# A change to a kernel

A Trainium2 kernel in Tile for eight cores. Each change is traced through the code before it is run; then its result is given, and at the end why.

## The inputs

From the reference program:

~~~python
D_MODEL = 4096
BATCH = 1
SEQ = 256
DEPTH = 1
POOL_WINDOWS = (2, 4, 8, 16)
POOL_GROUPS = 4
POOL_WIDTH = D_MODEL // 2
POOL_GROUP_DIM = POOL_WIDTH // POOL_GROUPS
HEAD_DIM = 128
N_Q_HEADS = D_MODEL // 256
N_KV_HEADS = N_Q_HEADS // 4
GQA_GROUP = N_Q_HEADS // N_KV_HEADS
NSA_WIDTH = N_Q_HEADS * HEAD_DIM
KV_WIDTH = N_KV_HEADS * HEAD_DIM
N_NSA_BRANCHES = 3
CMP_BLOCK = 32
CMP_STRIDE = 16
SLC_BLOCK = 64
SLC_TOPK = 16
WINDOW = 512
Q_BLOCK = 128
N_MERGE = 2
IN_WIDTHS = (POOL_WIDTH, POOL_WIDTH, NSA_WIDTH, NSA_WIDTH, KV_WIDTH, KV_WIDTH, KV_WIDTH, KV_WIDTH, KV_WIDTH, KV_WIDTH, N_NSA_BRANCHES * N_Q_HEADS, N_MERGE * D_MODEL)
IN_WIDTH = 2 * POOL_WIDTH + 2 * NSA_WIDTH + 6 * KV_WIDTH + N_NSA_BRANCHES * N_Q_HEADS + N_MERGE * D_MODEL
EPS = 1e-6
NEG_INF = -1e30
FORCED_SCORE = 1e6
kernel_name = 'hybrid_pool_nsa_gated_trunk'
_drawn_inputs = setup_float32
def setup_float32(seed: int = 0) -> dict:
    key = jax.random.key(0)
    ks = jax.random.split(key, 16)
    def nrm(k, shape, s):
        return jax.random.normal(k, shape, jnp.float32) * s
    return {
        'x': nrm(ks[0], (BATCH, SEQ, D_MODEL), 1.0),
        'norm_g': 1.0 + nrm(ks[1], (DEPTH, D_MODEL), 0.02),
        'w_in': nrm(ks[2], (DEPTH, D_MODEL, IN_WIDTH), D_MODEL ** -0.5),
        'merge_bias': nrm(ks[3], (DEPTH, N_MERGE, D_MODEL), 0.01),
        'pool_w': nrm(ks[4], (DEPTH, POOL_GROUPS, POOL_GROUP_DIM, POOL_GROUP_DIM), POOL_GROUP_DIM ** -0.5),
        'pool_scale': 1.0 + nrm(ks[5], (DEPTH, POOL_WIDTH), 0.1),
        'q_norm_g': 1.0 + nrm(ks[6], (DEPTH, HEAD_DIM), 0.02),
        'k_norm_g': 1.0 + nrm(ks[7], (DEPTH, N_NSA_BRANCHES, HEAD_DIM), 0.02),
        'cmp_pe': nrm(ks[8], (DEPTH, 2, CMP_BLOCK, HEAD_DIM), 0.1),
        'cmp_w1': nrm(ks[9], (DEPTH, 2, CMP_BLOCK * HEAD_DIM, HEAD_DIM), (CMP_BLOCK * HEAD_DIM) ** -0.5),
        'cmp_b1': nrm(ks[10], (DEPTH, 2, HEAD_DIM), 0.01),
        'cmp_w2': nrm(ks[11], (DEPTH, 2, HEAD_DIM, HEAD_DIM), HEAD_DIM ** -0.5),
        'w_pool_up': nrm(ks[12], (DEPTH, POOL_WIDTH, D_MODEL), POOL_WIDTH ** -0.5),
        'w_nsa_up': nrm(ks[13], (DEPTH, NSA_WIDTH, D_MODEL), NSA_WIDTH ** -0.5),
        'w_out': nrm(ks[14], (DEPTH, D_MODEL, D_MODEL), D_MODEL ** -0.5),
    }
def setup_float32(seed=0):
    import zlib
    import numpy as np
    out = dict(_drawn_inputs(seed))
    spreads = {}
    factors = {'norm_g': 6.14,
     'merge_bias': 36.201,
     'q_norm_g': 8.0,
     'k_norm_g': 8.0,
     'cmp_pe': 6.917,
     'cmp_b1': 27.772}
    for name, (base, spread) in spreads.items():
        noise = np.random.default_rng([zlib.crc32(name.encode()), seed]).standard_normal(out[name].shape)
        drawn = base * np.exp(spread * noise) if base else spread * noise
        out[name] = jnp.asarray(drawn.astype(out[name].dtype))
    for name, factor in factors.items():
        out[name] = (out[name] * factor).astype(out[name].dtype)
    return out
def setup_inputs():
    return {k: jnp.asarray(v).astype(jnp.bfloat16) for k, v in setup_float32(0).items()}
~~~

## The kernel

This version passes the check below. Parts that the changes do not touch are left out, as marked.

~~~python
from contextlib import ExitStack
import ml_dtypes
import numpy as np
from concourse import bass, mybir
from concourse.masks import make_identity
F32 = mybir.dt.float32
F16 = mybir.dt.float16
ENG = mybir.EngineType
BF = mybir.dt.bfloat16
ALU = mybir.AluOpType
ACTF = mybir.ActivationFunctionType
AX = mybir.AxisListType
EPS = 1e-6
NEG = -1e30
T = 256
KT = 32
C_PU, C_PZ, C_Q, C_NZ, C_KV, C_G, C_M = 0, 2048, 4096, 6144, 8192, 11264, 11312
FA, FP = 3, 5
POOLF0 = 4 * FA * 128
def input_shard_spec():
# ... lines 21 to 41 stand in the diff
            lo = max(t + 1 - w, 0)
            for s in range(lo, t + 1):
                a[g, s % 128, s // 128, t] += 1.0 / (t + 1 - lo)
            a[g, t % 128, t // 128, t] -= 1.0
    return f, a.reshape(4, 128, 512).astype(ml_dtypes.bfloat16)
def kernel(tc, ins, outs):
    nc = tc.nc
    x = ins["x"][0]
    w_in = ins["w_in"][0]
# ... lines 51 to 55 left out
    cf_d = nc.inline_tensor(cf, name="cf")
    ca_d = nc.inline_tensor(ca, name="ca")
    with ExitStack() as es:
        P = es.enter_context(tc.sbuf_pool(name="main", bufs=1))
        xgT = P.tile([128, KT, T], BF, name="xgT")
        every = P.tile([128, 8, 4, T], BF, name="every")
        everyp = P.tile([128, 8, 4, T], BF, name="everyp")
        mine = P.tile([128, 4, T], BF, name="mine")
# ... lines 64 to 78 left out
        gvec = P.tile([32, 128], BF, name="gvec")
        gT = P.tile([128, 32], F32, name="gT")
        vecs = P.tile([128, 128], BF, name="vecs")
        vT = P.tile([128, 128], F32, name="vT")
        ident = P.tile([128, 128], BF, name="ident")
        identf = P.tile([128, 128], F32, name="identf")
        identh = P.tile([128, 128], F16, name="identh")
        warmf = P.tile([128, 1], F32, name="warmf")
        ss = P.tile([128, 2, 5], F32, name="ss")
        rstd = P.tile([128, 2], F32, name="rstd")
# ... lines 89 to 94 stand in the diff
        mhalf = P.tile([128, 16], F32, name="mhalf")
        nc.vector.memset(mhalf[:], -0.5)
        nc.vector.memset(kcmine[:], 0.0)
        nc.vector.memset(vecs[:], 0.0)
        warm = xres[:, 0, :]
        nc.vector.memset(warm, 0.0)
        ones = P.tile([128, 1], BF, name="ones")
        nc.vector.memset(ones[:], 1.0)
        W = es.enter_context(tc.sbuf_pool(name="w", bufs=11))
        xc = []
        for i in range(1):
            xw = W.tile([128, 4096], BF, name="wt", tag="wt")
            xc += [xw[:, j * 1024:(j + 1) * 1024].rearrange("p (t c) -> p t c", t=2) for j in range(4)]
        def xload(c, eng=None):
            (eng or nc.sync).dma_start(out=xc[c], in_=x[:, c * 512:(c + 1) * 512].rearrange("(t p) c -> p t c", p=128))
        nc.scalar.dma_start(out=gvec[:], in_=ins["norm_g"][0, :].rearrange("(k p) -> k p", p=128))
        make_identity(nc, ident[:])
        nc.vector.tensor_copy(identf[:], ident[:])
        nc.vector.tensor_copy(identh[:], ident[:])
# ... lines 114 to 125 stand in the diff
            s_o = cc.sems[3:6] + cc.sems[12:14]
# ... lines 127 to 164 stand in the diff
                                return
# ... lines 166 to 309 stand in the diff
                        for k0, nk in chunks(32, ncol):
                            if parts is None:
                                wv = wload(src, k0 * 128, src_c, ncol, nk)
                            else:
                                wv = wtile()[:, :nk * ncol].rearrange("p (k c) -> p k c", k=nk)
                                for i, c0 in enumerate(parts):
                                    nc.sync.dma_start(out=wv[:, :, i * 128:(i + 1) * 128], in_=rows(src, k0 * 128, nk, c0, 128))
                            for k in range(nk):
                                mm_t(acc, wv[:, k, :], k0 + k, nb)
                                yield 1
                        for i in range(nb):
                            post(i, half_of(acc, i))
                    sz = S.tile([128, 4, T], F32, name="sz")
                    def post_z(i, ps):
# ... lines 324 to 328 left out
                    def mgroups():
                        for m in range(2):
                            def post_m(i, ps, m=m):
                                ms = TMP.tile([128, T], F32, name="ms_", tag="zs")
# ... lines 333 to 356 left out
                        return hid
                    def w12():
                        w1 = wtile()[:].rearrange("p (l c) -> p l c", l=16)
                        nc.sync.dma_start(out=w1, in_=ins["cmp_w1"][0, ci].rearrange("(l p i) c -> p l (i c)", p=128, i=2))
                        w2 = S.tile([128, 128], BF, name="w2")
                        nc.sync.dma_start(out=w2[:], in_=ins["cmp_w2"][0, ci])
                        return w1, w2
                    kg = S.tile([128, 3], F32, name="kg")
# ... lines 365 to 376 stand in the diff
                            wv = wtile()[:, :nk * 652].rearrange("p (k c) -> p k c", k=nk)
                            nc.sync.dma_start(out=wv[:, :, 0:640], in_=rows(w_in, k0 * 128, nk, h * 640 + C_KV + 512, 640))
                            nc.gpsimd.tensor_copy(wv[:, :, 640:652], gw[:, k0:k0 + nk, :])
                            wkv += [wv[:, k, :] for k in range(nk)]
                        def kvgroup():
                            for kt in range(KT):
                                for t in range(2):
                                    for i, (c0, n) in enumerate(((0, 384), (384, 268))):
                                        nc.tensor.matmul(akv[i][t][:, 0:n], lhsT=xgT[:, kt, t * 128:(t + 1) * 128], rhs=wkv[kt][:, c0:c0 + n], start=(kt == 0), stop=(kt == 31))
                                yield 1
# ... lines 387 to 420 stand in the diff
                        ksq = S.tile([128, 5, 2], F32, name="ksq")
                        for t in range(2):
                            for i, n in ((0, 3), (1, 2)):
                                ksb = TMP.tile([128, 2, T], F32, name="ksb", tag="sb1")[:].rearrange("p a b -> p (a b)")[:, 0:n * 128]
                                nc.scalar.activation(ksb, akv[i][t][:, 0:n * 128], ACTF.Square)
                                nc.vector.tensor_reduce(out=ksq[:, 3 * i:3 * i + n, t], in_=ksb.rearrange("p (u d) -> p u d", d=128), axis=AX.X, op=ALU.add)
                        for t in range(2):
                            nc.scalar.activation(gt[:, t, :, :].rearrange("p a b -> p (a b)"), akv[1][t][:, 256:268], ACTF.Tanh, scale=rh[:, t:t + 1])
                        nc.vector.tensor_scalar(out=gt[:], in0=gt[:], scalar1=0.5, scalar2=0.5, op0=ALU.mult, op1=ALU.add)
                        kn = S.tile([128, 5, 2], F32, name="kn")
# ... lines 431 to 437 stand in the diff
                            dst = [kvself[:, t:t + 1, :] if u == 4 else kvmine[t][:, bass.ds(((h + u) % 4) * 2, 1), :] for t in range(2)]
                            nc.scalar.activation(dst[0], kvp(u, 0).rearrange("p (o f) -> p o f", o=1), ACTF.Copy, scale=ck[:, u, 0:1])
                            nc.vector.tensor_scalar(out=dst[1], in0=kvp(u, 1).rearrange("p (o f) -> p o f", o=1), scalar1=ck[:, u, 1:2], scalar2=None, op0=ALU.mult)
# ... lines 441 to 447 stand in the diff
                        cc.wait_inc(s_kv, 16, acquire=[kvall])
                        cc.wait_inc(s_kc, 8, acquire=[kcall[:]])
                        nc.vector.tensor_copy(kvall[:, bass.ds(h * 2 + 1, 1), :], kvself[:].rearrange("p (o t) f -> p o (t f)", o=1))
                        def kvunit(p):
                            return kvall[:, bass.ds(p * 2 - (p + 7 - h) // 8 - (p + 6 - h) // 8, 1), :]
                        kcT = S.tile([128, 1, 16], F16, name="kcT")
                        nc.vector.tensor_copy(kcT[:], kcall[:, bass.ds(h * 2 + 1, 1), :])
                        cvf = TMP.tile([128, T], F32, name="cvf", tag="tz")[:].bitcast(F16).rearrange("p (a b c) -> p a b c", a=2, b=2)
                        for r in range(2):
                            nc.vector.tensor_copy(cvf[:, :, :, r * 64:(r + 1) * 64], kvunit(0).rearrange("p o (t d e) -> p (o t) e d", t=2, e=2))
                        for p, e in ((1, 0), (3, 1), (2, 1), (4, 0)):
                            src = kvunit(p).rearrange("p o f -> p (o f)")
# ... lines 460 to 482 left out
                        sc = S.tile([128, 4, 2, 16], F32, name="sc")
# ... lines 484 to 494 left out
                        def stA(j):
                            for t in range(2):
                                K = 128 * (t + 1)
                                ps = misc()
# ... lines 499 to 502 left out
                        def stB1(j):
                            for t in range(2):
                                K = 128 * (t + 1)
# ... lines 506 to 514 left out
                        def stB2(j):
                            for t in range(2):
                                K = 128 * (t + 1)
# ... lines 518 to 520 left out
                                pb = TMP.tile([128, 2, K], BF, name="pb", tag=f"pb{t}")
# ... lines 522 to 524 left out
                        def stC(j):
                            pt = misc(BF)
                            for t in range(2):
                                pb = sbs[j, t]
# ... lines 529 to 533 left out
                            ptb = TMP.tile([128, 1024], BF, name="ptb", tag="ptb")
# ... lines 535 to 537 left out
                        def stD(j):
                            ptb = sbs[j]
# ... lines 540 to 562 left out
                        for j in range(4):
# ... lines 564 to 573 left out
                                stB1(j + 2)
                            fill(mg, (9, 7, 6, 5)[j])
                            stD(j)
                            if j % 2 == 1:
                                cc.remote_dma_broadcast_einops(every[:, :, j - 1:j + 1, :], mine[:, j - 1:j + 1, :], remote_sem=s_gn[j // 2], repeat="R p a f -> S p R a f")
                        drain(mg)
                    else:
                        u = S.tile([128, 2, 512], BF, name="u")
# ... lines 582 to 588 stand in the diff
                            nc.scalar.activation(u[:, t, :], acc[t][:], ACTF.Copy, scale=rstd[:, t:t + 1])
                        drain(zg)
                        ckk = S.tile([128, T], BF, name="ckk")
                        def post_k(i, ps):
                            nc.vector.tensor_tensor(ckk[:], ps, rstd_bc[:], op=ALU.mult)
                        drain(group_t(w_in, None, 128, post_k, parts=(h * 128 + C_KV,)))
                        w1, w2 = w12()
                        mg = mgroups()
# ... lines 597 to 619 left out
                        cc.remote_dma_broadcast_einops(kcall[:], kcmine[:], remote_sem=s_kc, repeat="R p f -> S p R f")
# ... lines 621 to 624 left out
                        for fb in range(4):
                            ps = misc()
# ... lines 627 to 631 left out
                        cc.wait_inc(s_kv, 16, acquire=[kvall])
                        nc.gpsimd.tensor_copy(mine[:, 3, 0:4], kvall[:, 0::2, 0])
                        for ob in range(4):
                            ps = misc()
# ... lines 636 to 638 left out
                        cc.remote_dma_broadcast_einops(everyp[:], mine[:], remote_sem=s_gp, repeat="R p a f -> S p R a f")
                        gated.append(5)
                        cc.wait_inc(s_kc, 8, acquire=[kcall[:]])
                        drain(mg)
# ... lines 643 to 653 left out
                    cc.wait_inc(s_gp, 8, acquire=[everyp[:, 1::2]])
                    for i in range(2):
                        cc.wait_inc(s_gn[i], 8, acquire=[every[:, 0::2, 2 * i:2 * i + 2]])
# ... lines 657 to 666 left out
                    for half in range(2):
# ... lines 668 to 671 left out
                        for b in range(nf):
                            for n, kt in enumerate(nsa_kt):
                                nc.tensor.matmul(bk[b][:, o:o + 128], lhsT=upw[16 + kt][:, b * 128:(b + 1) * 128], rhs=every[:, 2 * (kt // 4), kt % 4, hs_], start=(n == 0), stop=(n == 15))
                            yt = TMP.tile([128, 128], F32, name="yt", tag="yt")
                            nc.vector.scalar_tensor_tensor(out=yt[:], in0=th[:, 1, b, hs_], scalar=1.0, in1=bk[b][:, o:o + 128], op0=ALU.add, op1=ALU.mult)
                            nc.vector.tensor_tensor(ymine[half][:, b, :], yt[:], pg[:, b, hs_], op=ALU.add)
                            for i, (b0, b1) in enumerate(ysp):
                                if b + 1 == b1:
                                    cc.remote_dma_broadcast_einops(yall[half][:, :, b0:b1, :], ymine[half][:, b0:b1, :], remote_sem=s_y[half][i], repeat="R p a f -> S p R a f")
                        for i in range(2):
                            ra, rp = ((0, 2), (0, 3)) if i == 0 else ((2, 3), (3, 5))
                            cc.wait_inc(s_y[half][i], 16, acquire=[yall[half][:, 0::2, ra[0]:ra[1]], yall[half][:, 1::2, rp[0]:rp[1]]])
                    order = [(s, b) for s in range(8) for b in (range(2) if s % 2 == 0 else range(3))] + [(s, b) for s in range(8) for b in ((2,) if s % 2 == 0 else (3, 4))]
                    for oi, (half, c0, ncol) in enumerate(osz):
                        ps = bank()
                        for n, (slot, b) in enumerate(order):
                            kt = (slot // 2) * FA + b if slot % 2 == 0 else 4 * FA + (slot // 2) * FP + b
                            nc.tensor.matmul(ps[:, 0:ncol], lhsT=yall[half][:, slot, b, :], rhs=wout[kt // 8][:, kt % 8, c0:c0 + ncol], start=(n == 0), stop=(n == 31))
                        nc.vector.scalar_tensor_tensor(out=omine[oi], in0=ps[:, 0:ncol], scalar=0.5, in1=xres[:, half, c0:c0 + ncol], op0=ALU.mult, op1=ALU.add)
                        cc.remote_dma_broadcast_einops(oall[oi], omine[oi], remote_sem=s_o[oi], repeat="R p f -> S p R f")
                        cc.wait_inc(s_o[oi], 16, acquire=[oall[oi]])
# ... lines 693 to 696 left out
                        for si in (((0,), (), (1,), (), (2, 3)) if attn else ((),) * 5)[oi]:
                            sh, sc = si // 2, (si % 2) * 256
                            nc.sync.dma_start(out=out[sh * 128:sh * 128 + 128, :].rearrange("p (r f) -> p r f", r=8)[:, :, sc:sc + 256], in_=ostore[si])
                    if attn:
                        ps = bank()
# ... lines 702 to 707 left out
~~~

## The check

Each version is built for the chip and then run in the instruction-level simulator with its race detector on. The run must end, and the outputs must be finite and agree with the reference within bounds. A version can fail by a data race, a semaphore race, a deadlock, NaN or inf, wrong values, a read of memory that it has not written, or a refusal by the build. The simulator fills memory that was never written with NaN and refuses most reads of bytes that still belong to an earlier tile. Tile gives a tile its slot at its first write; tiles of one tag take their slots in the order in which the code first writes them, while other ready work may be reordered; a deadlock over slots is found when the kernel is built. The race detector takes semaphore waits and drains, with what follows from them, as order. Queue order serves between TensorE's matmuls and transposes, except in the row-tile case below; on another engine it does not order a compute instruction's write after an earlier compute instruction's read, whatever the distance. It also counts as data races, when nothing orders them, two engines on one PSUM bank and 32-partition quadrant, reads included; two matmuls from different row tiles of one tiling mode into one bank and quadrant; and two Pool instructions in which different Q7 cores both read or both write the same 16 partitions, the cores being counted from each operand's start partition. A wait on an engine's compute instruction covers its earlier compute instructions. Most reads of SBUF or PSUM bytes last written under another tensor's name are refused, padding included.

## Change 1, to the kernel above

~~~diff
--- before.py
+++ after.py
@@ -21,21 +21,23 @@
     return {}
 def const_tables():
     p = np.arange(128)[:, None]
-    f = np.zeros((4, 128, 4 + 2 + 512 + 32 + 5), np.float32)
+    sc = np.zeros((4, 128, 6), np.float32)
+    f = np.zeros((4, 128, 512 + 32 + 6), np.float32)
     for h in range(4):
         for j in range(4):
-            f[h, :, j] = 2.0 ** (-8.0 * (4 * h + j + 1) / 16)
-    f[:, :, 4] = (np.arange(128) >= 31)[None]
-    f[:, :, 5] = 1.0
+            sc[h, :, j] = 2.0 ** (-8.0 * (4 * h + j + 1) / 16)
+    sc[:, :, 4] = (np.arange(128) >= 31)[None]
+    sc[:, :, 5] = 1.0
     for t in range(2):
         tok = t * 128 + p
         key = np.arange(256)[None]
-        f[:, :, 6 + t * 256:6 + (t + 1) * 256] = np.where(key <= tok, key - tok, NEG)
+        f[:, :, t * 256:(t + 1) * 256] = np.where(key <= tok, key - tok, NEG)
         end = np.arange(15)[None] * 16 + 31
-        f[:, :, 518 + t * 16:518 + t * 16 + 15] = np.where(end <= tok, end - tok, NEG)
+        f[:, :, 512 + t * 16:512 + t * 16 + 15] = np.where(end <= tok, end - tok, NEG)
     for h in range(4):
         for i in range(5):
-            f[h, :, 550 + i] = 1.0 if (h * 5 + i) // 4 in (1, 3) else 0.0
+            f[h, :, 544 + i] = 1.0 if (h * 5 + i) // 4 in (1, 3) else 0.0
+    f = np.concatenate([sc.view(ml_dtypes.bfloat16), f.astype(ml_dtypes.bfloat16)], axis=2)
     a = np.zeros((4, 128, 2, 256), np.float64)
     for g, w in enumerate((2, 4, 8, 16)):
         for t in range(256):
@@ -89,6 +91,10 @@
         ssmine = P.tile([128, 2], F32, name="ssmine")
         ssall = P.tile([128, 8, 2], F32, name="ssall")
         xmine = xres[:, 1, :]
+        rb = P.tile([128, 2, 128], F32, name="rb")
+        s2 = P.tile([128, 2], F32, name="s2")
+        gTo = P.tile([128, 2], F32, name="gTo")
+        gvo = P.tile([128, 2], BF, name="gvo")
         rstd_bc = P.tile([128, T], F32, name="rstd_bc")
         mh = P.tile([128, 2, FP], F32, name="mh")
         th = P.tile([128, 2, FP, T], F16, name="th")
@@ -114,12 +120,33 @@
         xload(0)
         xload(1, nc.scalar)
         nc.scalar.activation(warmf[:], warm[:, 0:1], ACTF.Exp)
-        with tc.psum_pool(name="warmp", bufs=1) as WP:
-            wps = WP.tile([128, 512], F32, name="wps")
-            for i in range(8):
-                nc.tensor.matmul(wps[:], lhsT=warm[:, 0:128], rhs=warm, start=True, stop=True)
+        PA = es.enter_context(tc.psum_pool(name="pa", bufs=2))
+        PB = es.enter_context(tc.psum_pool(name="pb", bufs=2))
+        def ptile(pool, dt=F32):
+            return pool.tile([128, 512 if dt == F32 else 1024], dt, name="pt", tag="pt")
+        wps = ptile(PB)
+        for i in range(5):
+            nc.tensor.matmul(wps[:], lhsT=warm[:, 0:128], rhs=warm, start=True, stop=True)
         pid = nc.partition_id()
         h = pid // 2
+        eng5 = {ENG.PE, ENG.Activation, ENG.DVE, ENG.SP, ENG.Pool}
+        gated = []
+        def wtile():
+            t = W.tile([128, 4096], BF, name="wt", tag="wt")
+            if gated:
+                gated[0] -= 1
+                if gated[0] < 0:
+                    gated.clear()
+                    nc.gpsimd.memset(t[:, 0:1], 0.0)
+            return t
+        def rows(src, r0, nk, c0, ncol):
+            return src[r0:r0 + nk * 128, bass.ds(c0, ncol)].rearrange("(k p) c -> p k c", p=128)
+        def wload(src, r0, c0, ncol, nk):
+            v = wtile()[:, :nk * ncol].rearrange("p (k c) -> p k c", k=nk)
+            nc.sync.dma_start(out=v, in_=rows(src, r0, nk, c0, ncol))
+            return v
+        V_QG, V_KG, V_B1, V_PE, V_SC, V_MB = 0, 1, 4, 32, 64, 68
+        mb = ins["merge_bias"][0]
         with tc.collective(replica_groups=[list(range(8))], sems=16,
                            shared_outs=[every[:], everyp[:], kcall[:], yk[:], xgT[:, 16:32, :], ssall[:]]) as cc:
             s_kc, s_gp, s_kv = cc.sems[0:3]
@@ -127,38 +154,112 @@
             s_gn = cc.sems[6:8]
             s_x = cc.sems[14:16]
             s_y = [cc.sems[8:10], cc.sems[10:12]]
+            xo = mine[:, 0:2, :]
+            wc = []
+            acc = [ptile(PA), ptile(PA)]
+            kts = [[c * 4 + k for k in range(4)] for c in range(4)] + [[16 + 8 * (c % 2) + c // 2 + 2 * k for k in range(4)] for c in range(4)]
+            thf = th[:].rearrange("p a b t -> p (a b t)")
+            def wcload(c):
+                if c % 2 == 0:
+                    wc.append(wtile()[:].rearrange("p (k c) -> p k c", k=8))
+                col = h * 512 + ((pid + 1) % 2) * C_Q
+                dst = wc[-1][:, (c % 2) * 4:(c % 2) * 4 + 4, :]
+                if c < 4:
+                    nc.sync.dma_start(out=dst, in_=rows(w_in, c * 512, 4, col, 512))
+                else:
+                    src = w_in[2048 + (c % 2) * 1024:3072 + (c % 2) * 1024, bass.ds(col, 512)].rearrange("(k e p) c -> e p k c", e=2, p=128)
+                    nc.sync.dma_start(out=dst, in_=src[c // 2 - 2])
+            def xtrans(c):
+                ps = ptile(PB, BF)
+                for k in range(4):
+                    for t in range(2):
+                        nc.tensor.transpose(ps[:, k * 256 + t * 128:k * 256 + t * 128 + 128], xc[c][:, t, k * 128:(k + 1) * 128], ident[:])
+                for k in range(4):
+                    kt = c * 4 + k
+                    if k % 2 == 0:
+                        nc.vector.tensor_scalar(out=xgT[:, kt, :], in0=ps[:, k * 256:(k + 1) * 256], scalar1=gT[:, kt:kt + 1], scalar2=None, op0=ALU.mult)
+                    else:
+                        nc.scalar.activation(xgT[:, kt, :], ps[:, k * 256:(k + 1) * 256], ACTF.Copy, scale=gT[:, kt:kt + 1])
+            def xown():
+                nc.vector.tensor_copy(gTo[:], gvo[:])
+                ps = ptile(PB, BF)
+                for k in range(2):
+                    for t in range(2):
+                        nc.tensor.transpose(ps[:, k * 256 + t * 128:k * 256 + t * 128 + 128], xo[:, t, k * 128:(k + 1) * 128], ident[:])
+                nc.vector.tensor_scalar(out=xmine[:, 0:256], in0=ps[:, 0:256], scalar1=gTo[:, 0:1], scalar2=None, op0=ALU.mult)
+                nc.scalar.activation(xmine[:, 256:512], ps[:, 256:512], ACTF.Copy, scale=gTo[:, 1:2])
+                xdst = xgT[:, 16:32, :].rearrange("p (s a) t -> p s a t", a=2)
+                cc.remote_dma_broadcast_einops(xdst[:, :, 0, :], xmine[:, 0:256], remote_sem=s_x[0], repeat="R p f -> S p R f")
+                gated.append(0)
+                for c in (4, 5):
+                    wcload(c)
+                nc.scalar.activation(thf[:, 0:256].bitcast(BF), xo[:, 0, :], ACTF.Square, accum_out=ssmine[:, 0:1])
+                nc.vector.tensor_tensor_reduce(out=thf[:, 1280:1792].bitcast(F32), in0=xo[:, 1, :], in1=xo[:, 1, :], scale=1.0, scalar=0.0, op0=ALU.mult, op1=ALU.add, accum_out=ssmine[:, 1:2])
+                for r, n, src in ((0, 1, ins["q_norm_g"][:, :]), (1, 3, ins["k_norm_g"][0]), (4, 2, ins["cmp_b1"][0])):
+                    nc.gpsimd.dma_start(out=vecs[r:r + n, :], in_=src)
+                cc.remote_dma_broadcast_einops(xdst[:, :, 1, :], xmine[:, 256:512], remote_sem=s_x[1], repeat="R p f -> S p R f")
+                gated.append(0)
+                for c in (6, 7):
+                    wcload(c)
+                cc.remote_dma_broadcast_einops(ssall[:], ssmine[:], remote_sem=s_x[1], repeat="R p f -> S p R f")
+            def xsq(c):
+                nc.scalar.activation(thf[:, 0:512].bitcast(BF), xc[c][:, 0, :], ACTF.Square, accum_out=ss[:, 0, c:c + 1])
+                nc.vector.tensor_tensor_reduce(out=thf[:, 1280:2304].bitcast(F32), in0=xc[c][:, 1, :], in1=xc[c][:, 1, :], scale=1.0, scalar=0.0, op0=ALU.mult, op1=ALU.add, accum_out=ss[:, 1, c:c + 1])
+            with tc.manual_schedule(engines=eng5):
+                nc.gpsimd.dma_start(out=gvo[:], in_=ins["norm_g"][0, bass.ds(pid * 256 + 2048, 256)].rearrange("(k p) -> p k", p=128))
+                for c in range(4):
+                    if c > 1:
+                        xload(c)
+                    wcload(c)
+                    if c == 0:
+                        nc.sync.dma_start(out=xo, in_=x[:, bass.ds(pid * 256 + 2048, 256)].rearrange("(t p) c -> p t c", p=128))
+                psv = ptile(PB, BF)
+                nc.tensor.transpose(psv[:, 0:32], gvec[:], ident[0:32, 0:32])
+                nc.vector.tensor_copy(gT[:], psv[:, 0:32])
+                xtrans(0)
+                xtrans(1)
+                for c in range(8):
+                    if c == 1:
+                        xown()
+                        xsq(0)
+                        xsq(1)
+                    if c in (2, 3):
+                        xtrans(c)
+                        xsq(c)
+                    if c == 4:
+                        cc.wait_inc(s_x[0], 16, acquire=[xgT[:, 16:32, :].rearrange("p (s a) t -> p s a t", a=2)[:, :, 0, :]])
+                    if c == 6:
+                        cc.wait_inc(s_x[1], 32, acquire=[xgT[:, 16:32, :].rearrange("p (s a) t -> p s a t", a=2)[:, :, 1, :], ssall[:]])
+                        nc.vector.tensor_reduce(out=ss[:, :, 4], in_=ssall[:].rearrange("p s t -> p t s"), axis=AX.X, op=ALU.add)
+                        nc.vector.tensor_reduce(out=s2[:], in_=ss[:], axis=AX.X, op=ALU.add)
+                        nc.vector.tensor_scalar(out=s2[:], in0=s2[:], scalar1=1.0 / 4096, scalar2=EPS, op0=ALU.mult, op1=ALU.add)
+                        nc.gpsimd.tensor_tensor(rstd[:], s2[:], mhalf[:, 0:2], op=ALU.pow)
+                        for t in range(2):
+                            nc.vector.tensor_copy(rb[:, t, :], rstd[:, t:t + 1].broadcast_to([128, 128]))
+                    for k in range(4):
+                        for t in range(2):
+                            nc.tensor.matmul(acc[t][:], lhsT=xgT[:, kts[c][k], t * 128:(t + 1) * 128], rhs=wc[c // 2][:, (c % 2) * 4 + k, :], start=(c == 0 and k == 0), stop=(c == 7 and k == 3))
             def program(attn):
+                gated.clear()
                 nf = FA if attn else FP
                 f0 = h * (FA * 128) if attn else h * (FP * 128) + POOLF0
                 with ExitStack() as st:
                     S = st.enter_context(tc.sbuf_pool(name="arm", bufs=1))
                     TMP = st.enter_context(tc.sbuf_pool(name="tmp", bufs=2))
-                    nmm = 4 if attn else 6
-                    MM = st.enter_context(tc.psum_pool(name="mm", bufs=nmm))
-                    MS = st.enter_context(tc.psum_pool(name="ms", bufs=8 - nmm))
-                    st.enter_context(tc.manual_schedule(engines={ENG.PE, ENG.Activation, ENG.DVE, ENG.SP, ENG.Pool}))
+                    MM = st.enter_context(tc.psum_pool(name="mm", bufs=4))
+                    st.enter_context(tc.manual_schedule(engines=eng5))
+                    rot = [0, 0]
                     def bank():
+                        rot[0] += 1
+                        if not attn and rot[0] % 3 == 0:
+                            return ptile(PA)
                         return MM.tile([128, 512], F32, name="mm", tag="mm")
                     def misc(dt=F32):
-                        return MS.tile([128, 512 if dt == F32 else 1024], dt, name="ms", tag="ms")
-                    gated = []
-                    def wtile():
-                        t = W.tile([128, 4096], BF, name="wt", tag="wt")
-                        if gated:
-                            gated[0] -= 1
-                            if gated[0] < 0:
-                                gated.clear()
-                                nc.gpsimd.memset(t[:, 0:1], 0.0)
-                        return t
+                        rot[1] += 1
+                        return ptile(PA if attn and rot[1] % 2 == 1 else PB, dt)
                     def chunks(n, ncol):
                         m = 4096 // ncol
                         return [(k, min(m, n - k)) for k in range(0, n, m)]
-                    def rows(src, r0, nk, c0, ncol):
-                        return src[r0:r0 + nk * 128, bass.ds(c0, ncol)].rearrange("(k p) c -> p k c", p=128)
-                    def wload(src, r0, c0, ncol, nk):
-                        v = wtile()[:, :nk * ncol].rearrange("p (k c) -> p k c", k=nk)
-                        nc.sync.dma_start(out=v, in_=rows(src, r0, nk, c0, ncol))
-                        return v
                     def fill(gen, n):
                         for _ in range(n):
                             if next(gen, None) is None:
@@ -166,144 +267,50 @@
                     def drain(gen):
                         for _ in gen:
                             pass
-                    mb = ins["merge_bias"][0]
-                    loads = [(1, ins["q_norm_g"][:, :]), (3, ins["k_norm_g"][0]), (2, ins["cmp_b1"][0])]
-                    V_QG, V_KG, V_B1, V_PE, V_SC, V_MB = 0, 1, 4, 32, 64, 68
                     ci = 1 if attn else 0
-                    loads += [(32, ins["cmp_pe"][0, ci])]
-                    loads += [(4, ins["pool_scale"][0, bass.ds(h * 512, 512)].rearrange("(k p) -> k p", p=128))]
+                    loads = [(V_PE, 32, ins["cmp_pe"][0, ci]), (V_SC, 4, ins["pool_scale"][0, bass.ds(h * 512, 512)].rearrange("(k p) -> k p", p=128))]
                     for m in range(2):
-                        loads += [(nf, mb[m, bass.ds(f0, nf * 128)].rearrange("(k p) -> k p", p=128))]
-                    r = 0
-                    gvo = S.tile([128, 2], BF, name="gvo")
-                    nc.gpsimd.dma_start(out=gvo[:], in_=ins["norm_g"][0, bass.ds(pid * 256 + 2048, 256)].rearrange("(k p) -> p k", p=128))
-                    for n, src in loads:
-                        if r == 6:
-                            r = V_PE
+                        loads += [(V_MB + m * nf, nf, mb[m, bass.ds(f0, nf * 128)].rearrange("(k p) -> k p", p=128))]
+                    for r, n, src in loads:
                         nc.gpsimd.dma_start(out=vecs[r:r + n, :], in_=src)
-                        r += n
-                    nv = r
+                    nv = V_MB + 2 * nf
                     if attn:
-                        cst = S.tile([128, 555], F32, name="cst")
+                        cstt = S.tile([128, 562], BF, name="cst")
+                        cst = cstt[:, 0:12].bitcast(F32)
                     else:
                         am = S.tile([128, 2, 256], BF, name="am")
-                    if not attn:
                         fid = S.tile([128, 2, 2, 64], BF, name="fid")
-                    wc = []
-                    c_first = (C_Q if attn else C_PU)
                     pe2 = S.tile([128, 2, 16], F32, name="pe2")
                     fpe = TMP.tile([128, T], F32, name="fpe", tag="zs")[:].bitcast(BF)[:, 0:256].rearrange("p (a b c) -> p a b c", a=2, b=2)
-                    xo = mine[:, 0:2, :]
-                    def wcload(c):
-                        if c % 2 == 0:
-                            wc.append(wtile()[:].rearrange("p (k c) -> p k c", k=8))
-                        nc.sync.dma_start(out=wc[-1][:, (c % 2) * 4:(c % 2) * 4 + 4, :], in_=rows(w_in, c * 512, 4, h * 512 + c_first, 512))
-                    for c in range(4):
-                        if c > 1:
-                            xload(c)
-                        wcload(c)
-                        if c == 0:
-                            nc.sync.dma_start(out=xo, in_=x[:, bass.ds(pid * 256 + 2048, 256)].rearrange("(t p) c -> p t c", p=128))
-                    psv = misc(BF)
-                    nc.tensor.transpose(psv[:, 0:32], gvec[:], ident[0:32, 0:32])
-                    nc.vector.tensor_copy(gT[:], psv[:, 0:32])
-                    def xtrans(c):
-                        ps = misc(BF)
-                        for k in range(4):
-                            for t in range(2):
-                                nc.tensor.transpose(ps[:, k * 256 + t * 128:k * 256 + t * 128 + 128], xc[c][:, t, k * 128:(k + 1) * 128], ident[:])
-                        for k in range(4):
-                            kt = c * 4 + k
-                            if k % 2 == 0:
-                                nc.vector.tensor_scalar(out=xgT[:, kt, :], in0=ps[:, k * 256:(k + 1) * 256], scalar1=gT[:, kt:kt + 1], scalar2=None, op0=ALU.mult)
-                            else:
-                                nc.scalar.activation(xgT[:, kt, :], ps[:, k * 256:(k + 1) * 256], ACTF.Copy, scale=gT[:, kt:kt + 1])
-                    def xown():
-                        gTo = S.tile([128, 2], F32, name="gTo")
-                        nc.vector.tensor_copy(gTo[:], gvo[:])
-                        ps = misc(BF)
-                        for k in range(2):
-                            for t in range(2):
-                                nc.tensor.transpose(ps[:, k * 256 + t * 128:k * 256 + t * 128 + 128], xo[:, t, k * 128:(k + 1) * 128], ident[:])
-                        nc.vector.tensor_scalar(out=xmine[:, 0:256], in0=ps[:, 0:256], scalar1=gTo[:, 0:1], scalar2=None, op0=ALU.mult)
-                        nc.scalar.activation(xmine[:, 256:512], ps[:, 256:512], ACTF.Copy, scale=gTo[:, 1:2])
-                        cc.remote_dma_broadcast_einops(xgT[:, 16:32, :].rearrange("p (s a) t -> p s (a t)", s=8), xmine, remote_sem=s_x[0], repeat="R p f -> S p R f")
-                        gated.append(0)
-                        for c in range(4, 8):
-                            wcload(c)
-                        junk = TMP.tile([128, 1024], BF, name="junk", tag="ptb")
-                        nc.scalar.activation(junk[:, 0:256], xo[:, 0, :], ACTF.Square, accum_out=ssmine[:, 0:1])
-                        junk2 = TMP.tile([128, 2, T], F32, name="junk2", tag="sb1")[:].rearrange("p a b -> p (a b)")
-                        nc.vector.tensor_tensor_reduce(out=junk2[:, 0:256], in0=xo[:, 1, :], in1=xo[:, 1, :], scale=1.0, scalar=0.0, op0=ALU.mult, op1=ALU.add, accum_out=ssmine[:, 1:2])
-                        cc.remote_dma_broadcast_einops(ssall[:], ssmine[:], remote_sem=s_x[1], repeat="R p f -> S p R f")
-                        if attn:
-                            nc.gpsimd.dma_start(out=cst[:], in_=cf_d[bass.ds(h, 1), :, :].rearrange("o p c -> p (o c)"))
-                        else:
-                            nc.gpsimd.dma_start(out=am[:].rearrange("p a b -> p (a b)"), in_=ca_d[bass.ds(h, 1), :, :].rearrange("o p c -> p (o c)"))
-                    def xsq(c):
-                        junk = TMP.tile([128, 1024], BF, name="junk", tag="ptb")
-                        nc.scalar.activation(junk[:, 0:512], xc[c][:, 0, :], ACTF.Square, accum_out=ss[:, 0, c:c + 1])
-                        junk2 = TMP.tile([128, 2, T], F32, name="junk2", tag="sb1")[:].rearrange("p a b -> p (a b)")
-                        nc.vector.tensor_tensor_reduce(out=junk2, in0=xc[c][:, 1, :], in1=xc[c][:, 1, :], scale=1.0, scalar=0.0, op0=ALU.mult, op1=ALU.add, accum_out=ss[:, 1, c:c + 1])
+                    def vec_setup():
+                        psv = ptile(PA if attn else PB, BF)
+                        nc.tensor.transpose(psv[:, :nv], vecs[:nv, :], ident[:nv, :nv])
+                        nc.vector.tensor_copy(vT[:, :nv], psv[:, :nv])
+                        nc.vector.tensor_scalar(out=mh[:, :, :nf], in0=vT[:, V_MB:V_MB + 2 * nf].rearrange("p (m f) -> p m f", m=2), scalar1=0.5, scalar2=None, op0=ALU.mult)
+                        nc.vector.tensor_scalar(out=kg[:], in0=vT[:, V_KG:V_KG + 3], scalar1=vT[:, V_QG:V_QG + 1], scalar2=None, op0=ALU.mult)
+                        for r in range(2):
+                            nc.vector.tensor_copy(fpe[V_PE:V_PE + 32, :, r, :], vecs[V_PE:V_PE + 32, :].rearrange("p (d e) -> p e d", e=2))
+                            if not attn:
+                                nc.vector.tensor_copy(fid[:, :, r, :], ident[:].rearrange("p (d e) -> p e d", e=2))
+                    def pe_setup():
+                        psp = ptile(PA if attn else PB)
+                        for r in range(2):
+                            for i in range(2):
+                                nc.tensor.matmul(psp[:, (r * 2 + i) * 16:(r * 2 + i) * 16 + 16], lhsT=fpe[V_PE:V_PE + 32, i].rearrange("p r d -> p (r d)"),
+                                                 rhs=ident[V_PE:V_PE + 32, V_PE + r:V_PE + 32:2], start=True, stop=True)
+                        for r in range(2):
+                            nc.vector.tensor_copy(pe2[r * 64:r * 64 + 64].rearrange("p a b -> p (a b)"), psp[r * 64:r * 64 + 64, r * 32:r * 32 + 32])
                     def mm_t(acc, wk, kt, nb):
                         for i in range(nb):
                             nc.tensor.matmul(acc[i // 2][:, (i % 2) * 256:(i % 2) * 256 + 256], lhsT=wk[:, i * 128:(i + 1) * 128], rhs=xgT[:, kt, :],
                                              start=(kt == 0 and i % 2 == 0), stop=(kt == 31), skip_group_check=True)
-                    def mm_tok(acc, wk, kt, ncol):
-                        for t in range(2):
-                            nc.tensor.matmul(acc[t][:, 0:ncol], lhsT=xgT[:, kt, t * 128:(t + 1) * 128], rhs=wk[:, 0:ncol], start=(kt == 0), stop=(kt == 31))
                     def half_of(acc, i):
                         return acc[i // 2][:, (i % 2) * 256:(i % 2) * 256 + 256]
-                    rb = S.tile([128, 2, 128], F32, name="rb")
-                    def rstd_calc():
-                        s2 = S.tile([128, 2], F32, name="s2")
-                        nc.vector.tensor_reduce(out=s2[:], in_=ss[:], axis=AX.X, op=ALU.add)
-                        nc.vector.tensor_scalar(out=s2[:], in0=s2[:], scalar1=1.0 / 4096, scalar2=EPS, op0=ALU.mult, op1=ALU.add)
-                        nc.gpsimd.tensor_tensor(rstd[:], s2[:], mhalf[:, 0:2], op=ALU.pow)
-                        for t in range(2):
-                            nc.vector.tensor_copy(rb[:, t, :], rstd[:, t:t + 1].broadcast_to([128, 128]))
                     def rstd_spread():
-                        psr = bank() if attn else misc()
+                        psr = ptile(PA if attn else PB)
                         for t in range(2):
                             nc.tensor.matmul(psr[:, t * 128:(t + 1) * 128], lhsT=rb[:, t, :], rhs=identf[:], start=True, stop=True)
                         nc.vector.tensor_copy(rstd_bc[:], psr[:, 0:256])
-                    acc = [misc(), misc()] if attn else [bank(), bank()]
-                    xtrans(0)
-                    xtrans(1)
-                    for c in range(8):
-                        if c == 1:
-                            xown()
-                            xsq(0)
-                            xsq(1)
-                        if c in (1, 2):
-                            xtrans(c + 1)
-                            xsq(c + 1)
-                        if c == 4:
-                            cc.wait_inc(s_x[0], 16, acquire=[xgT[:, 16:32, :]])
-                        if c == 7:
-                            psp = misc()
-                            for r in range(2):
-                                for i in range(2):
-                                    nc.tensor.matmul(psp[:, (r * 2 + i) * 16:(r * 2 + i) * 16 + 16], lhsT=fpe[V_PE:V_PE + 32, i].rearrange("p r d -> p (r d)"),
-                                                     rhs=ident[V_PE:V_PE + 32, V_PE + r:V_PE + 32:2], start=True, stop=True)
-                            for r in range(2):
-                                nc.vector.tensor_copy(pe2[r * 64:r * 64 + 64].rearrange("p a b -> p (a b)"), psp[r * 64:r * 64 + 64, r * 32:r * 32 + 32])
-                            cc.wait_inc(s_x[1], 16, acquire=[ssall[:]])
-                            nc.vector.tensor_reduce(out=ss[:, :, 4], in_=ssall[:].rearrange("p s t -> p t s"), axis=AX.X, op=ALU.add)
-                            rstd_calc()
-                        if c == 6:
-                            psv = misc(BF)
-                            nc.tensor.transpose(psv[:, :nv], vecs[:nv, :], ident[:nv, :nv])
-                            nc.vector.tensor_copy(vT[:, :nv], psv[:, :nv])
-                            nc.vector.tensor_scalar(out=mh[:, :, :nf], in0=vT[:, V_MB:V_MB + 2 * nf].rearrange("p (m f) -> p m f", m=2), scalar1=0.5, scalar2=None, op0=ALU.mult)
-                            for r in range(2):
-                                nc.vector.tensor_copy(fpe[V_PE:V_PE + 32, :, r, :], vecs[V_PE:V_PE + 32, :].rearrange("p (d e) -> p e d", e=2))
-                            if not attn:
-                                for r in range(2):
-                                    nc.vector.tensor_copy(fid[:, :, r, :], ident[:].rearrange("p (d e) -> p e d", e=2))
-                        for k in range(4):
-                            kt = c * 4 + k
-                            (mm_t if attn else mm_tok)(acc, wc[c // 2][:, kt % 8, :], kt, 4 if attn else 512)
                     def group_t(src, src_c, ncol, post, parts=None):
                         nb = ncol // 128
                         acc = [bank() for _ in range((nb + 1) // 2)]
@@ -365,12 +372,15 @@
                     if attn:
                         qh = S.tile([128, 4, T], F16, name="qh")
                         kv = S.tile([128, 5, T], F16, name="kv")
-                        sq = kv[:, 0:4, :].bitcast(BF)
-                        akv = [[bank(), bank()], [misc(), misc()]]
+                        qtok = kv[:, 0:4, :].rearrange("p a t -> p (a t)").rearrange("p (t c) -> p t c", t=2)
+                        nzg = group_t(w_in, h * 512 + C_NZ, 512, post_z)
+                        fill(nzg, 16)
+                        akv = [[bank(), bank()], [ptile(PB), ptile(PB)]]
                         gt = S.tile([128, 2, 4, 3], F32, name="gt")
                         kvmine = [mine[:].rearrange("p a f -> p (a f)").bitcast(F16).rearrange("p (s f) -> p s f", s=8), S.tile([128, 8, 128], F16, name="kvmine")[:]]
                         kvself = S.tile([128, 2, 128], F16, name="kvself")
                         gw = S.tile([128, KT, 12], BF, name="gw")
+                        nc.sync.dma_start(out=cstt[:], in_=cf_d[bass.ds(h, 1), :, :].rearrange("o p c -> p (o c)"))
                         nc.sync.dma_start(out=gw[:], in_=rows(w_in, 0, KT, h * 12 + C_G, 12))
                         wkv = []
                         for k0, nk in chunks(32, 652):
@@ -387,34 +397,41 @@
                         def kvp(u, t):
                             return akv[0][t][:, u * 128:(u + 1) * 128] if u < 3 else akv[1][t][:, (u - 3) * 128:(u - 2) * 128]
                         kvg = kvgroup()
+                        ssq = S.tile([128, 4, 2], F32, name="ssq")
+                        for t in range(2):
+                            nc.scalar.activation(qtok[:, t, :], acc[t][:], ACTF.Copy, scale=rstd[:, t:t + 1])
+                        for t in range(2):
+                            for j in range(4):
+                                jk = TMP.tile([128, 128], F32, name="jk", tag="yt")
+                                nc.scalar.activation(jk[:], qtok[:, t, j * 128:(j + 1) * 128], ACTF.Square, accum_out=ssq[:, j, t:t + 1])
                         rstd_spread()
+                        fill(kvg, 4)
+                        psq = ptile(PA, F16)
                         for j in range(4):
-                            nc.vector.tensor_tensor(qh[:, j, :], half_of(acc, j), rstd_bc[:], op=ALU.mult)
-                            nc.scalar.activation(sq[:, j, :], qh[:, j, :], ACTF.Square)
-                        fill(kvg, 8)
-                        nc.vector.tensor_scalar(out=kg[:], in0=vT[:, V_KG:V_KG + 3], scalar1=vT[:, V_QG:V_QG + 1], scalar2=None, op0=ALU.mult)
+                            for t in range(2):
+                                nc.tensor.transpose(psq[:, j * 256 + t * 128:j * 256 + t * 128 + 128], qtok[:, t, j * 128:(j + 1) * 128], identh[:])
+                        nc.vector.tensor_copy(qh[:].rearrange("p j t -> p (j t)"), psq[:])
+                        vec_setup()
+                        fill(kvg, 4)
+                        pe_setup()
                         r2 = S.tile([128, 2], F32, name="r2")
                         nc.vector.tensor_tensor(r2[:], rstd[:], rstd[:], op=ALU.mult)
                         rh = S.tile([128, 2], F32, name="rh")
                         nc.vector.tensor_scalar(out=rh[:], in0=rstd[:], scalar1=0.5, scalar2=None, op0=ALU.mult)
-                        psn = misc()
-                        for i in range(4):
-                            for t in range(2):
-                                nc.tensor.matmul(psn[:, i * 2 + t:i * 2 + t + 1], lhsT=sq[:, i, t * 128:(t + 1) * 128], rhs=ones[:], start=True, stop=True)
                         cn = S.tile([128, 4, 2], F32, name="cn")
                         cq = S.tile([128, 4, 2], F32, name="cq")
                         def rms_coef(dst, ssq, tmp, n, mul):
                             nc.vector.tensor_tensor(tmp, ssq, r2[:].rearrange("p (o b) -> p o b", o=1).broadcast_to([128, n, 2]), op=ALU.mult)
                             nc.vector.tensor_scalar(out=tmp, in0=tmp, scalar1=1.0 / 128, scalar2=EPS, op0=ALU.mult, op1=ALU.add)
                             nc.gpsimd.tensor_tensor(dst, tmp, mhalf[:, 0:n * 2].rearrange("p (a b) -> p a b", b=2), op=ALU.pow)
-                        nc.vector.tensor_scalar(out=cn[:], in0=psn[:, 0:8].rearrange("p (a b) -> p a b", b=2), scalar1=1.0 / 128, scalar2=EPS, op0=ALU.mult, op1=ALU.add)
+                        nc.vector.tensor_scalar(out=cn[:], in0=ssq[:], scalar1=1.0 / 128, scalar2=EPS, op0=ALU.mult, op1=ALU.add)
                         nc.gpsimd.tensor_tensor(cq[:], cn[:], mhalf[:, 0:8].rearrange("p (a b) -> p a b", b=2), op=ALU.pow)
                         nc.vector.tensor_scalar(out=cq[:], in0=cq[:], scalar1=128.0 ** -0.5, scalar2=None, op0=ALU.mult)
                         bias = [everyp[:, 2 * j].rearrange("p a f -> p (a f)").bitcast(F32).rearrange("p (o f) -> p o f", o=1) for j in range(4)]
                         bc = S.tile([128, 4, 32], F32, name="bc")
                         for j in range(4):
-                            nc.vector.tensor_scalar(out=bc[:, j, :], in0=cst[:, 518:550], scalar1=cst[:, j:j + 1], scalar2=None, op0=ALU.mult)
-                            nc.vector.tensor_scalar(out=bias[j][:, 0, :], in0=cst[:, 6:518], scalar1=cst[:, j:j + 1], scalar2=None, op0=ALU.mult)
+                            nc.vector.tensor_scalar(out=bc[:, j, :], in0=cstt[:, 524:556], scalar1=cst[:, j:j + 1], scalar2=None, op0=ALU.mult)
+                            nc.vector.tensor_scalar(out=bias[j][:, 0, :], in0=cstt[:, 12:524], scalar1=cst[:, j:j + 1], scalar2=None, op0=ALU.mult)
                         for t in range(2):
                             nc.gpsimd.memset(kvmine[t], 0.0)
                         drain(kvg)
@@ -431,7 +448,7 @@
                         ck = S.tile([128, 5, 2], F32, name="ck")
                         rms_coef(ck[:], ksq[:], kn[:], 5, None)
                         nc.vector.tensor_scalar(out=ck[:], in0=ck[:], scalar1=-1.0, scalar2=None, op0=ALU.add)
-                        nc.vector.tensor_tensor(ck[:], ck[:], cst[:, 550:555].rearrange("p (a o) -> p a o", o=1).broadcast_to([128, 5, 2]), op=ALU.mult)
+                        nc.vector.tensor_tensor(ck[:], ck[:], cstt[:, 556:561].rearrange("p (a o) -> p a o", o=1).broadcast_to([128, 5, 2]), op=ALU.mult)
                         for t in range(2):
                             nc.vector.tensor_scalar(out=ck[:, :, t], in0=ck[:, :, t], scalar1=1.0, scalar2=rstd[:, t:t + 1], op0=ALU.add, op1=ALU.mult)
                         for u in range(5):
@@ -441,7 +458,7 @@
                         for t in range(2):
                             cc.remote_dma_broadcast_einops(kvall[:, :, t * 128:(t + 1) * 128], kvmine[t], remote_sem=s_kv, rearrange="R P S F -> S P R F")
                         gated.append(6)
-                        drain(group_t(w_in, h * 512 + C_NZ, 512, post_z))
+                        drain(nzg)
                         mg = mgroups()
                         fill(mg, 13)
                         w1, w2 = w12()
@@ -582,7 +599,10 @@
                         zg = group_t(w_in, h * 512 + C_PZ, 512, post_z)
                         fill(zg, 4)
                         rstd_spread()
-                        nc.vector.tensor_scalar(out=kg[:], in0=vT[:, V_KG:V_KG + 3], scalar1=vT[:, V_QG:V_QG + 1], scalar2=None, op0=ALU.mult)
+                        nc.sync.dma_start(out=am[:].rearrange("p a b -> p (a b)"), in_=ca_d[bass.ds(h, 1), :, :].rearrange("o p c -> p (o c)"))
+                        vec_setup()
+                        fill(zg, 4)
+                        pe_setup()
                         sch = S.tile([128, 4], F32, name="sch")
                         nc.vector.tensor_scalar(out=sch[:], in0=vT[:, V_SC:V_SC + 4], scalar1=0.5, scalar2=None, op0=ALU.mult)
                         for t in range(2):
~~~

### Trace

**Step 1, the hunks.**
- `const_tables`: `cf` becomes bf16, with six fp32 scalars viewed as 12 bf16 in front; new offsets.
- `rb`, `s2`, `gTo`, `gvo` move to pool `main`.
- The warm-up takes a tile of `PB` and has 5 matmuls; PSUM pools `PA`/`PB` (2 banks each) are made outside `program`, and `wtile`, `rows`, `wload`, `gated` move there.
- The first product, `xtrans`, `xown`, `xsq`, statistics and both `s_x` waits move in front of the branches; the broadcast is split in two; junk goes into `th`.
- `program`: `MM` has 4 banks, `bank`/`misc` borrow from `PA`/`PB`; `vec_setup`, `pe_setup` become functions.
- Attention arm: `qtok`, `ssq`, `psq`, early `nzg`, and `cstt` in place of `cst`.
- Pool arm: `am` load, `vec_setup`, `pe_setup` placed among `fill(zg, 4)`.

**Step 2, the table.** Do offsets and rounding hold? `sc.view` turns (4,128,6) fp32 into (4,128,12) bf16; `f` has 512+32+6 = 550 columns, so the total is 562, as `cstt`. Keys sit at 12:524, block ends at 12+512 = 524:556, selectors at 12+544 = 556:561. All three match the reads. `key - tok` goes to -255 and `end - tok` to about -224; integers up to 256 are exact in bf16, and -1e30 stays a huge negative. The slopes stay fp32 through `cstt[:, 0:12].bitcast(F32)`, starting at byte 0 of the tile. Closed. Unprinted uses of `cst` can reach only columns 0 to 5.

**Step 3, weights against activations.** Does weight row `k` meet the right `xgT` row? The second list in `kts` runs its own c from 0: entries 4 to 7 are 16,18,20,22; 24,26,28,30; 17,19,21,23; 25,27,29,31. `wcload(5)`: base 2048+1024, `src[5 // 2 - 2]` = `src[0]`, so e = 0 and row = 3072 + 256k + p, kt 24+2k. `wcload(7)`: e = 1, kt 25+2k. Both agree. Buffer: `wc[c // 2]`, halves `(c % 2) * 4 + k`; wc[2] comes from c = 4, wc[3] from c = 6. Column: an even `pid` gives `(pid+1)%2` = 1, C_Q; an odd one gives C_PU. Even slots carry the attention values (`every[:, 0::2]`), so that fits.

**Step 4, the exchange.** Rank R sends kt 16+2R first, to `xdst[:, :, 0, :]`, and 17+2R second. `xown` transposes k = 0, 1 from column `pid*256+2048`, scaled by `gTo[:, k]`; right. Counts: one broadcast by eight ranks met 16 before, so `s_x[0]` stays 16, and `s_x[1]` takes the odd half plus `ssall`, 32, the full total; no partial value is waited on. At c = 4 and 5 only even rows are read, acquired; at c = 6 the odd rows and `ssall` are acquired before `tensor_reduce`. A peer's odd write beside an even read touches different bytes. None of these broadcasts stands behind an `s_x` wait, so no cross-core cycle here.

**Step 5, loop order and reads before writes.** c = 0 uses kt 0 to 3 (`xtrans(0)`); c = 1 uses 4 to 7 (`xtrans(1)`); c = 2 and 3 each transpose first. `ss` columns 0 to 3 come from `xsq` at c = 1, 2, 3, and column 4 from `ssall`, before `s2`. `mhalf`, `gT`, `gvo` are written earlier. `acc[t]` starts at c = 0, k = 0 and stops at c = 7, k = 3, each alone in its bank, so the Trainium skill's bank-wide clearing by a first matmul harms no neighbour.

**Step 6, junk in `th`.** 2·5·256 = 2560 f16. ACT writes at most 0:512; VectorE 1280:2304, 512 fp32 at byte 2560, aligned. Disjoint, in bounds, and never read as junk.

**Step 7, gating and slots of `wt`.** `gated.append(0)`; `wcload(4)` makes a tile, the counter goes to -1, the list is cleared and column 0 is memset before the DMA covers it. `wcload(5)` makes none. The same at 6. `program` clears the list. Tiles: xw, wc 4, nz 2, wkv 6 = 13 over 11 slots: the last two wait for xw and wc[0], freed by `xsq(3)` and c = 1, neither behind SP's waiting loads. Then `drain(nzg)` loads two more, after `drain(kvg)`. No cycle.

**Step 8, PSUM slots, attention.** `PA` 2 + `PB` 2 + `MM` 4 = 8. `group_t` is a generator, so `fill(nzg, 16)` takes two `MM` banks, `akv[0]` two more, `akv[1]` both of `PB`. Until `akv` is consumed, only `rstd_spread`, `psq`, `vec_setup`, `pe_setup` ask for banks, all from `PA`, after the `qtok` copies read `acc`. `mg` starts after `drain(nzg)`. `misc` then alternates over four banks.

**Step 9, PSUM slots, pool arm.** `zg` takes calls 1 and 2, both `MM`; call 3, `PA`, is the `ckk` group, after `u` has read `acc`. Two in three from `MM` and one in three from `PA` is a rotation of six. The three setups use `PB`, idle by then.

**Step 10, `acc` across the branches.** Both arms read `acc`, filled outside, and both then reuse its banks. Could a release that counts the readers in the second arm block the first? The lines that call `program` are left out, and how a release is placed over two branches is not shown. This stays an open risk of a build-time slot deadlock, not a finding.

**Step 11, q path.** `acc[t]` holds tokens by columns; `qtok` is f16 scaled by `rstd[:, t]`, its bytes the first four units of `kv`. `psq` is F16 with `identh` F16, 8 transposes of 128 columns, 2 KiB, unit step, even: the paired two-byte writes the Trainium skill describes land whole. Index j·256+t·128 matches `qh`. `ssq` is [token, j, t] fp32, the layout that `psn` had, and feeds `cn`. `jk` shares tag `yt` at the same size. All legal.

**Step 12, vectors.** Rows 0, 1:4, 4:6, 32:64, 64:68, 68:68+2nf; nv is 74 or 78, as before, with the gap zeroed by `memset(vecs)`. `fpe` takes a `zs` slot in `vec_setup` and ends in `pe_setup`; in the pool arm the `fill(zg, 4)` between reaches kt 8 of 32, so no `post_z` asks for `zs`. `kg` exists by the time of the call. `pe_setup` writes its bank from one row tile only.

**Step 13, warm-up.** `wps` is never read, and its slot passes to later PE transposes; `psv` uses K = 32 rows, a different tiling mode from the full-array warm-up. Growth in `main` is about 1 KiB while `arm` loses as much; no space worry.

**Step 14, weighing.** Layouts, counts, offsets and slot orders agree. The riskiest new access is the read of odd `xgT` rows at c = 6, closed by `cc.wait_inc(s_x[1], 32, ...)`. The remaining doubt is the release of `acc` over the two branches. The forecast is a pass.

Verdict before the run: it passes the check (chance of passing: 77 in 100).

### Result

The version deadlocked.

~~~text
concourse.bass_interp.DeadlockException: Deadlock detected!
Tile pt_491 (needed by I-492, InstMatmult from kernel.py::312) is waiting for a slot of tag 'pt' (without tag= or offset=, a tile's tag is its name) of pool 'pa' (bufs=2); all of that tag's slots are held by pt_167, pt_168.
Tile wt_910 (needed by I-911, InstDMACopy from kernel.py::146) is waiting for a slot of tag 'wt' (without tag= or offset=, a tile's tag is its name) of pool 'w' (bufs=11); all of that tag's slots are held by wt_454, wt_457, wt_460, wt_463, wt_466, wt_469, wt_704, wt_738, wt_794, wt_826, wt_837.
If the tiles on a line above must be live at the same time, raise bufs= for their tag or give some of them another tag.
Core 0, ins I-493, InstMatmult from kernel.py::312 deadlocked waiting for instruction I-492, InstMatmult from kernel.py::312 to start in instruction I-493
Core 0, ins I-494, InstTensorCopy from kernel.py::313 deadlocked waiting for instruction I-492, InstMatmult from kernel.py::312 to complete in instruction I-494
Core 0, ins I-494, InstTensorCopy from kernel.py::313 deadlocked waiting for instruction I-493, InstMatmult from kernel.py::312 to complete in instruction I-494
Core 0, ins I-495, InstMatmult from kernel.py::395 deadlocked waiting for instruction I-493, InstMatmult from kernel.py::312 to start in instruction I-495
Core 0, ins I-496, InstMatmult from kernel.py::395 deadlocked waiting for instruction I-495, InstMatmult from kernel.py::395 to start in instruction I-496
Core 0, ins I-497, InstMatmult from kernel.py::395 deadlocked waiting for instruction I-496, InstMatmult from kernel.py::395 to start in instruction I-497
Core 0, ins I-499, InstMatmult from kernel.py::395 deadlocked waiting for instruction I-495, InstMatmult from concourse/kernel
~~~

## Trying a fix

Step 10's risk is the fault. Line 312 is `psr` of `rstd_spread`; `pt_491` needs a `pa` slot while `pt_167`, `pt_168`, the two `acc` tiles, stay held for their readers in both arms. The `wt_910` line likely follows from that stall. The message is cut.

~~~diff
--- before.py
+++ after.py
@@ -240,4 +240,7 @@
                         for t in range(2):
                             nc.tensor.matmul(acc[t][:], lhsT=xgT[:, kts[c][k], t * 128:(t + 1) * 128], rhs=wc[c // 2][:, (c % 2) * 4 + k, :], start=(c == 0 and k == 0), stop=(c == 7 and k == 3))
+                accs = [thf[:, t * 1024:(t + 1) * 1024].bitcast(F32) for t in range(2)]
+                nc.scalar.activation(accs[0], acc[0][:], ACTF.Copy)
+                nc.vector.tensor_copy(accs[1], acc[1][:])
             def program(attn):
                 gated.clear()
@@ -400,5 +403,5 @@
                         ssq = S.tile([128, 4, 2], F32, name="ssq")
                         for t in range(2):
-                            nc.scalar.activation(qtok[:, t, :], acc[t][:], ACTF.Copy, scale=rstd[:, t:t + 1])
+                            nc.scalar.activation(qtok[:, t, :], accs[t], ACTF.Copy, scale=rstd[:, t:t + 1])
                         for t in range(2):
                             for j in range(4):
@@ -607,5 +610,5 @@
                         nc.vector.tensor_scalar(out=sch[:], in0=vT[:, V_SC:V_SC + 4], scalar1=0.5, scalar2=None, op0=ALU.mult)
                         for t in range(2):
-                            nc.scalar.activation(u[:, t, :], acc[t][:], ACTF.Copy, scale=rstd[:, t:t + 1])
+                            nc.scalar.activation(u[:, t, :], accs[t], ACTF.Copy, scale=rstd[:, t:t + 1])
                         drain(zg)
                         ckk = S.tile([128, T], BF, name="ckk")
~~~

Both `acc` banks get their last reader before the branches, so `pa` is free for either arm. The fp32 copies take 2048 of the 2560 f16 columns of `th`, start at bytes 0 and 2048, and add no space. The junk there is finished, and the merge groups write `th` only after `qtok` and `u` have read. What remains is a later fault that the deadlock hid, in `wt` slots or in the left-out lines. Chance of passing: 77 in 100.

The patched version passed the check.

The run confirms that nothing in either arm needs the `acc` banks any longer and that no second fault was hidden; the patched version was not run on a chip. The patch cures the fault and keeps the change. It costs two extra copies ahead of the branches, and `th` stays occupied until an arm has read it. That the merge groups are what writes `th` rests on left-out lines. No other printed place needs mending.

## Why change 1 failed

The rule is Tile's own, and the runs bear it out: a tile's release depends on all its accessors, so the release of a tile made before the branches and read in both arms stands after the second arm's reads, out of reach of a request inside the first. Before the change each arm made its own `acc` from its own pools, with `acc = [misc(), misc()] if attn else [bank(), bank()]`, and no release of an `acc` tile spanned both.

On a chip. The build stops while the instructions are being ordered, so no program exists and nothing reaches a chip.

The trace in hindsight. Step 10 asked the right question, "Could a release that counts the readers in the second arm block the first?", and left it as "an open risk" because the calls of `program` and the placing of a release were not shown. The calls were not needed: `acc` is created once before `program`, both arms' reads of it are printed, and a release depends on every accessor. With `bufs=2` and both slots held, the first `ptile(PA)` inside the attention arm cannot be served.

Step 8 holds the main error. "all from `PA`, after the `qtok` copies read `acc`" takes the reads of one arm as the end of the tile's life. Step 14 then listed "slot orders agree" although step 10 had not closed.

To carry over. When a tile filled before a branch is read in both arms, count it as holding its slot until the whole branch ends, and check that the tiles of that tag which either arm needs at the same time fit in the slots that remain.
